# A change to a kernel

A Trainium2 kernel in Tile. Each change is traced through the code before it is run; then its result is given, and at the end why.

## The inputs

From the reference program:

~~~python
D_MODEL = 1024
BATCH = 1
SEQ = 128
DEPTH = 2
DEC_BATCH = 1
DEC_SEQ = 512
PAST_LEN = 128
GRID_W = 64
N_MIXERS = 2
N_FOURIER_LAYERS = (DEPTH + 1) // 2
N_NA_LAYERS = DEPTH // 2
N_HEADS = 16
HEAD_DIM = D_MODEL // N_HEADS
N_FOURIER_GROUPS = 8
FOURIER_GROUP_DIM = D_MODEL // N_FOURIER_GROUPS
WIN_ROWS_MAX = 8
WIN_COLS = 16
D_FF = 2816
N_MOD = 9
RMS_EPS = 1e-6
kernel_name = "hybrid_fnet_natten_macaron_step"
_drawn_inputs = setup_inputs
def setup_inputs(seed: int = 0) -> dict:
    key = jax.random.key(seed)
    ks = jax.random.split(key, 18)
    f32 = jnp.float32
    def nrm(k, shape, scale):
        return jax.random.normal(k, shape, f32) * scale
    return {
        "x_prompt": nrm(ks[0], (BATCH, SEQ, D_MODEL), 1.0),
        "x_sample": nrm(ks[1], (DEC_BATCH, DEC_SEQ, D_MODEL), 1.0),
        "cache_k": nrm(ks[2], (DEC_BATCH, N_NA_LAYERS, N_HEADS, PAST_LEN, HEAD_DIM), 1.0),
        "cache_v": nrm(ks[3], (DEC_BATCH, N_NA_LAYERS, N_HEADS, PAST_LEN, HEAD_DIM), 1.0),
        "c": nrm(ks[4], (DEC_BATCH, D_MODEL), 1.0),
        "c_ctx": nrm(ks[5], (D_MODEL,), 1.0),
        "w_mod": nrm(ks[6], (DEPTH, D_MODEL, N_MOD * D_MODEL), 0.5 * D_MODEL ** -0.5),
        "b_mod": nrm(ks[7], (DEPTH, N_MOD * D_MODEL), 0.01),
        "norm_pre": 1.0 + nrm(ks[8], (DEPTH, 3, D_MODEL), 0.02),
        "norm_post": 1.0 + nrm(ks[9], (DEPTH, 3, D_MODEL), 0.02),
        "ffn_w1": nrm(ks[10], (DEPTH, 2, D_MODEL, 2 * D_FF), D_MODEL ** -0.5),
        "ffn_w2": nrm(ks[11], (DEPTH, 2, D_FF, D_MODEL), D_FF ** -0.5),
        "four_w_in": nrm(ks[12], (N_FOURIER_LAYERS, D_MODEL, D_MODEL), D_MODEL ** -0.5),
        "four_w_out": nrm(ks[13], (N_FOURIER_LAYERS, D_MODEL, D_MODEL), D_MODEL ** -0.5),
        "na_w_qkv": nrm(ks[14], (N_NA_LAYERS, D_MODEL, 3 * D_MODEL), D_MODEL ** -0.5),
        "na_w_out": nrm(ks[15], (N_NA_LAYERS, D_MODEL, D_MODEL), D_MODEL ** -0.5),
        "na_rpb": nrm(ks[16], (N_NA_LAYERS, N_HEADS, 2 * WIN_ROWS_MAX - 1, 2 * WIN_COLS - 1), 0.02),
    }
def setup_inputs(seed=0):
    import zlib
    import numpy as np
    out = dict(_drawn_inputs(seed))
    spreads = {}
    factors = {'b_mod': 2.987, 'norm_post': 5.421, 'na_rpb': 8.0}
    for name, (base, spread) in spreads.items():
        noise = np.random.default_rng([zlib.crc32(name.encode()), seed]).standard_normal(out[name].shape)
        drawn = base * np.exp(spread * noise) if base else spread * noise
        out[name] = __import__('jax').numpy.asarray(drawn.astype(out[name].dtype))
    for name, factor in factors.items():
        out[name] = (out[name] * factor).astype(out[name].dtype)
    return out
~~~

## The kernel

This version passes the check below. Parts that the changes do not touch are left out, as marked.

~~~python
from contextlib import ExitStack
from functools import partial
import numpy as np
import concourse.bacc as bacc
import concourse.bass as bass
import concourse.tile as tile
from concourse import mybir
from concourse.bass_utils import run_bass_kernel_spmd
from concourse.masks import make_identity
F32 = mybir.dt.float32
F32R = mybir.dt.float32r
AF = mybir.ActivationFunctionType
ALU = mybir.AluOpType
PSUM = bass.MemoryType.PSUM
P = 128
D = 1024
NCH = D // P
LAT = 512
CTX = 128
TOK = LAT + CTX
HALF = TOK // 2
DEPTH = 2
DFF = 2816
NF = DFF // P
HEADS = 16
HD = 64
QUADS = 4
GRID_W = 64
ROWS = 8
WIN = 16
GROUP = 128
EPS = 1e-6
MASKED = -1e30
UNIT = 1024
NWU = 6
NRAW = 4
NBLK = 20
SLICES = ((0, 4), (4, 8), (8, 12), (12, 16), (16, 22))
FAST = range(4, NF)
LATE = (NF - 2, NF - 1)
BEHIND = (36, 12, 28, 32, 12, 8)
BANKS = {"main": 4, "score": 2, "turn": 1, "sum": 1}
TEMPS = {"square": (2, TOK), "total": (2, TOK), "rms": (2, 3 * P), "left": (4, 384), "right": (3, 384)}
SEGS = (
# ... lines 45 to 47 left out
SPAN = ((0, HALF), (HALF, TOK))
BOTH = ((0, 0), (1, 0), (0, 1), (1, 1))
BM = 896
KL = 640
QUERY_SEGS = (((0, HALF, 64),), ((HALF, 448, HALF + 64), (448, LAT, 0)))
KEY_SEGS = (((0, P, P), (P, HALF, 3 * P)), ((HALF, 384, HALF + 256), (384, LAT, 0)))
BLOCK_KEYS = (slice(0, 3), slice(3, 0, -1), slice(2, 5), slice(0, 5, 2))
BLOCK_BIAS = (slice(0, 5, 2), slice(3, 6), slice(4, 7), slice(3, 6))
TAKEN = (
# ... lines 57 to 61 left out
ORDER = (1, 2, 0, 3, "c")
QKV_ORDER = [("q", 0), ("k", 0), ("q", 1), ("k", 1), ("v0", 1), ("v1", 1), ("v0", 0), ("v1", 0), ("v0", 1), ("v1", 1)]
# ... lines 64 to 67 left out
QKV = list(dict.fromkeys(QKV_ORDER))
def queries(pair, p0):
    return pair[0][:, p0 * LAT : (p0 + 1) * LAT]
class Hidden:
    def __init__(self, block, quads):
        self.new, self.quads, self.blocks = block, quads, {}
    def block(self, part, c, half):
        key = (part, c // 4, half) if self.quads else (part, c // 2)
        if key not in self.blocks:
            self.blocks[key] = self.new(F32R).rearrange("p (c t) -> p c t", c=4 if self.quads else 2)
        return self.blocks[key]
    def at(self, part, c, half, n=1):
        b = self.block(part, c, half)
        if self.quads:
            return b[:, c % 4 : c % 4 + n, :]
        lo, hi = SPAN[half]
        return b[:, c % 2 : c % 2 + n, lo:hi]
    def chunk(self, c, half):
        return self.at(0, c, half)[:, 0, :], self.at(1, c, half)[:, 0, :]
    def tokens(self, part, c, a, b):
        return self.block(part, c, 0)[:, c % 2, a:b]
class Kernel:
    def __init__(self, ctx, tc, io, subs=6):
        self.tc, self.nc, self.io, self.subs = tc, tc.nc, io, subs
        pool = lambda name, bufs, **k: ctx.enter_context(tc.tile_pool(name=name, bufs=bufs, **k))
        self.keep = pool("keep", 1)
        self.raw = pool("raw", NRAW)
        self.wts = pool("wts", NWU)
# ... lines 96 to 114 left out
    def name(self, what):
        self.serial += 1
        return f"{what}_{self.serial}"
    def bank(self, kind="main"):
        return self.psum.tile([P, 512], F32, tag=kind, name=self.name(kind), bufs=BANKS[kind])
    def temp(self, kind):
        n, width = TEMPS[kind]
        return self.tmp.tile([P, width], F32, tag=kind, name=self.name(kind), bufs=n)
    def ring(self, dt):
        return self.blkp.tile([P, 2 * TOK], dt, tag="blk", name=self.name("ring"))
    def col(self, n):
        return self.small.tile([P, n], F32, tag=f"col{n}", name=self.name("col"))
    def raw_tile(self, src, width=UNIT):
        t = self.raw.tile([P, UNIT], F32, tag="raw", name=self.name("raw"))[:, :width]
        self.nc.sync.dma_start(out=t, in_=src)
        return t
    def unit(self, i, ahead=3):
        while self.sent <= min(i + ahead, len(self.units) - 1):
            self.split_done[self.sent] = self.send(*self.units[self.sent])
            self.sent += 1
        return self.split_done[i]
    def send(self, kind, src):
        nc, two, one = self.nc, slice(512, UNIT), slice(0, 512)
        at = slice(0, UNIT)
# ... lines 139 to 141 left out
        elif kind == "sums":
            up, gate = self.raw_tile(src), self.fast["gate"]
            raw = self.raw.tile([P, UNIT], F32, tag="raw", name=self.name("sums"))
# ... lines 145 to 158 left out
        else:
            hi, lo = (self.wts.tile([P, UNIT], F32R, tag=tag, name=self.name(tag))[:, :n] for tag in ("hi", "lo"))
# ... lines 161 to 167 left out
    def mix(self):
        raw = self.mixed.pop(0)
        hi, lo = (self.ring(F32R)[:, :UNIT] for _ in range(2))
        self.split(hi, lo, raw)
        return hi, lo
    def behind(self, n=1):
        for _ in range(n):
            if self.background:
                self.background.pop(0)()
    def split(self, hi, lo, src):
        a = self.nc.scalar.activation(hi, src, AF.Copy)
        return a, self.nc.vector.tensor_tensor(lo, src, hi.bitcast(F32), op=ALU.subtract)
    def behind_of(self, *instructions):
        stack = ExitStack()
        for i in instructions:
            stack.enter_context(self.tc.issue_after(i.ins))
        return stack
    def mm3(self, out, whi, wlo, xhi, xlo, start, stop, more=False):
        mm = partial(self.nc.tensor.matmul, skip_group_check=True) if more else self.nc.tensor.matmul
        mm(out, whi, xhi, start=start, stop=False)
        mm(out, whi, xlo, start=False, stop=False)
        self.latest = mm(out, wlo, xhi, start=False, stop=stop)
        self.tick(3 * 0.46 * max(256, out.free_size()))
    def tick(self, ns):
        self.now += ns
        for half in (0, 1):
            while self.side[half] and self.side[half][0] <= self.now:
                self.step(half)
        while self.woven and self.due <= self.now:
            self.due += self.pace
            self.woven.pop(0)()
    def step(self, half):
        due, gen = self.side[half]
        wait = next(gen, None)
        self.side[half] = None if wait is None else (max(due, 0) + wait, gen)
    def launch(self, half, gen, wait):
        assert self.side[half] is None
        self.normed[half] = [False, False]
        self.side[half] = (self.now + wait, gen)
    def finish(self, half):
        while self.side[half]:
            self.step(half)
    def proj(self, w, at, half, ktiles=NCH, kind="main"):
        ps = self.bank(kind)
        for k in range(ktiles):
            a = at(k)
            self.mm3(ps[:, :HALF], w[0][:, a : a + P], w[1][:, a : a + P], *self.h.chunk(k, half), k == 0, k == ktiles - 1)
        return ps
    def multi(self, ws, half):
        pss = [self.bank() for _ in ws]
        for k in range(NCH):
            a = k * P
            for w, ps in zip(ws, pss):
                self.mm3(ps[:, :HALF], w[0][:, a : a + P], w[1][:, a : a + P], *self.h.chunk(k, half),
                         k == 0, k == NCH - 1)
        return pss
    def setup(self):
        nc, io, keep = self.nc, self.io, self.keep
        self.y = keep.tile([P, NCH, TOK], F32, name="y")
        self.wide = keep.tile([P, 2, D], F32, name="wide")
        self.vec = keep.tile([P, DEPTH * 120], F32, name="vec")
        self.sk = keep.tile([P, NCH, 2], F32, name="sk")
        self.mod = keep.tile([P, DEPTH, 2, 72], F32, name="mod")
        self.coef = keep.tile([P, DEPTH, 3, 3, 2, NCH], F32, name="coef")
        self.ones = keep.tile([P, P], F32, name="ones")
        self.ident = keep.tile([P, P], F32, name="ident")
        self.mean = keep.tile([P, 1], F32, name="mean")
        self.power = keep.tile([P, 3], F32, name="power")
        self.junk = keep.tile([P, D], mybir.dt.bfloat16, name="junk")
        nc.vector.memset(self.ones, 1.0)
        nc.vector.memset(self.mean, 1.0 / D)
        nc.vector.memset(self.power, -0.5)
        nc.vector.memset(self.mod, 0.0)
        make_identity(nc, self.ident)
# ... lines 242 to 246 left out
    def begin(self):
# ... lines 248 to 255 left out
        for idx in (1, 0):
            out = ps[:, idx * 256 : (idx + 1) * 256]
            for k in range(NCH):
                raw = self.wts.tile([P, UNIT], F32, tag=("hi", "lo")[k % 2], name=self.name("first"))
                load = nc.sync.dma_start(out=raw, in_=io["w_mod_k"][idx, k])
                for j in range(4):
                    self.latest = nc.tensor.matmul(out[32 * j : 32 * j + 32], self.conds[:, k, :],
                                                   raw[:, j * 256 : (j + 1) * 256], start=k == 0, stop=k == NCH - 1)
                if idx == 1 and k in (3, 5, 7):
                    next(chain)
                if idx == 0 and k == 4:
                    self.unit(0, 0)
            with self.tc.high_priority():
# ... lines 269 to 313 left out
    def new_x(self, n):
        self.xs[n] = [self.ring(F32).rearrange("p (c t) -> p c t", c=2) for _ in range(NCH // 2)]
    def xpair(self, n, c, half):
        lo, hi = SPAN[half]
        return self.xs[n][c // 2][:, :, lo:hi]
    def bias_of(self, layer, idx):
        a = layer * 120 + idx * NCH
        return self.vec[:, a : a + NCH]
    def gain_of(self, layer, sub, post):
        a = layer * 120 + 72 + (24 if post else 0) + sub * NCH
        return self.vec[:, a : a + NCH]
    def gemv(self, raw, layer, j, conds=(0, 1)):
        for cond in conds:
            last = self.nc.vector.scalar_tensor_tensor(
                out=self.junk, in0=raw, scalar=1.0, in1=self.wide[:, cond, :],
                op0=ALU.mult, op1=ALU.mult, accum_out=self.mod[:, layer, cond, j : j + 1])
        return last
# ... lines 331 to 346 left out
    def pair(self, tile, c, half, n=2):
        lo, hi = SPAN[half]
        return tile[:, c : c + n, lo:hi]
    def sum_square(self, acc, src):
        nc = self.nc
        if acc is None:
            acc = self.temp("total").rearrange("p (c t) -> p c t", c=2)
            nc.scalar.activation(acc, src, AF.Square)
            return acc
        sq = self.temp("square").rearrange("p (c t) -> p c t", c=2)
        self.squared = nc.scalar.activation(sq, src, AF.Square)
        nc.vector.tensor_tensor(acc, acc, sq, op=ALU.add)
        return acc
    def weigh(self, layer, sub, half, m, acc):
        if m % 2:
            acc = self.sum_square(acc, self.pair(self.y, m - 1, half))
            for i in (m - 1, m):
                for s, e, cond in SEGS[half]:
                    y = self.y[:, i, s:e]
                    self.nc.scalar.activation(y, y, AF.Copy, scale=self.coef[:, layer, sub, 2, cond, i : i + 1])
        return acc
    def weigh_last(self, layer, sub, half, m, acc, ps):
        nc = self.nc
        lo, hi = SPAN[half]
# ... lines 371 to 381 left out
    def inverse_rms(self, acc, root=2200, fold=1800):
# ... lines 383 to 393 left out
        with in_turn():
            for i, part in enumerate(acc):
                for j, t in enumerate(cuts):
                    self.meant = nc.tensor.matmul(ps[:, j : j + 1], part[:, t : t + P], self.mean, start=i == j == 0 or len(acc) == 1,
                                     stop=i == len(acc) - 1, skip_group_check=len(acc) > 1)
        col = self.col(3)
        with high():
            self.summed = nc.vector.tensor_scalar_add(col, ps[:, :3], EPS)
            nc.gpsimd.tensor_tensor(col, col, self.power, op=ALU.pow)
        yield root
        ps, other = self.bank("sum"), self.bank("turn") if final else None
        with in_turn():
            for bank, (j, t) in ((p, cut) for p in (ps, other) if p is not None for cut in enumerate(cuts)):
                self.spread = nc.tensor.matmul(bank[:, t : t + P], col[:, j : j + 1].to_broadcast([P, P]), self.ident,
                                               start=True, stop=True)
        r = self.temp("rms")[:, :HALF]
# ... lines 410 to 415 left out
    def pre(self, layer, sub, half, acc=None, fold=1800):
# ... lines 417 to 426 left out
        for c in range(0, NCH, 2):
            with high() if c == 0 else ExitStack():
                t = self.pair(self.y, c, half)
                nc.vector.tensor_tensor(t, self.xpair(n, c, half), rb.to_broadcast([P, 2, HALF]), op=ALU.mult)
                for i in (c, c + 1):
                    for s, e, cond in SEGS[half]:
# ... lines 433 to 436 left out
                        else:
                            nc.scalar.activation(t, t, AF.Identity, bias=k[:, 0], scale=k[:, 1])
                self.ready = self.split(h.at(0, c, half, 2), h.at(1, c, half, 2), self.pair(self.y, c, half))
            yield 2200
    def post(self, layer, sub, half, acc, last):
        nc = self.nc
        lo, hi = SPAN[half]
        r = yield from self.inverse_rms(acc, 2800 if half and sub != 1 else 2200)
        if type(r) is tuple:
            self.leave(layer * 3 + sub + 1, half, *r)
            return
        acc = None
        for c in range(0, NCH, 2):
            with self.tc.high_priority() if c == NCH - 2 else ExitStack():
# ... lines 451 to 456 left out
                else:
                    acc = self.sum_square(acc, x)
            yield 1800 if half and sub != 1 else 2500
        yield 1000
        self.normed[half][0] = True
        return acc
    def leave(self, n, half, ps, r, other):
        nc = self.nc
        lo, hi = SPAN[half]
# ... lines 466 to 468 left out
        def times(engine, c, rb):
            t = self.pair(self.y, c, half)
            engine.tensor_tensor(t, t, rb[:, :HALF].unsqueeze(1).to_broadcast([P, 2, HALF]), op=ALU.mult)
            return t
        t = times(nc.vector, 4, ps)
        pss = [self.bank() for _ in range(2)]
        for what in (x(4), t):
            for i, p in enumerate(pss):
                with self.behind_of(self.meant):
                    nc.tensor.matmul(p[:, :HALF], self.ident, what[:, i, :], start=what is not t, stop=what is t)
        for engine, c, rb in ((nc.vector, 0, ps), (nc.gpsimd, 2, r), (nc.vector, 6, ps)):
# ... lines 480 to 485 left out
    def ffn(self, layer, which, base, boundary):
# ... lines 487 to 491 left out
        def hidden(f, v, half):
            lo, hi = SPAN[half]
            self.hid = self.split(g[f][:, 0, lo:hi], g[f][:, 1, lo:hi], v[:, :HALF])
        def w1(fs, half):
# ... lines 496 to 499 left out
            if len(fs) == 1 or n == half == 0:
                for f in fs:
                    for j in range(2):
                        w = self.unit(base + self.w1_at[f] + j)
                        with self.tc.issue_after(self.latest.ins):
                            pss.append(self.proj(w, lambda k: k * P, half, kind="score" if f == 2 else "main"))
            else:
                pss = self.multi([self.unit(base + self.w1_at[f] + j) for f in fs for j in range(2)], half)
# ... lines 508 to 516 left out
        def part(i, k):
            return sums[i][0][:, k, :], sums[i][1][:, k, :]
        def combine(step):
            if step == 0:
                if n:
                    self.spilled = [self.dram.tile([P, 2 * TOK], F32, tag=f"spill{c}", name=self.name("spill"))
# ... lines 523 to 541 left out
        def product(f, ps, unit, at, x, start):
            w = mixes[f] if unit is None else self.unit(base + self.w1_at[f] + unit)
            for k in range(4):
                a = at + k * P
                self.mm3(ps, w[0][:, a : a + P], w[1][:, a : a + P], *x(k), start and k == 0, k == 3, not start)
        def w1_fast(f):
            g[f] = self.ring(F32R).rearrange("p (a t) -> p a t", a=2)
            late = f in LATE
            a, q = (self.temp("left")[:, :HALF] for _ in range(2))
            s, v = (self.temp("right")[:, :HALF] for _ in range(2))
            x, y, z = (self.bank(kind)[:, :HALF] for kind in ("main", "score", "main"))
            product(f, x, 0, 0, lambda k: self.h.chunk(k, 0), True)
            with high():
# ... lines 555 to 575 left out
        def one(f, a, unit):
            w = self.bank()[:, :HALF]
            product(f, w, unit, 0, lambda k: part(1, k), True)
            with high():
                tt(a, a, w, op=ALU.add)
            return w
        def two(f, a, q, w, unit, at):
            product(f, w, unit, at, lambda k: self.h.chunk(4 + k, 1), False)
            with high():
                nc.vector.scalar_tensor_tensor(out=q, in0=w, scalar=-1.0, in1=q, op0=ALU.mult, op1=ALU.subtract)
                nc.scalar.activation(q, q, AF.Silu)
                tt(a, a, q, op=ALU.mult)
                hidden(f, a, 1)
        def tail(f):
            a, q = kept[f]
            two(f, a, q, one(f, a, None), None, 512)
        acc = [None, None]
        seeded = {}
        def seed(s, half, m):
            lo, hi = SPAN[half]
            ps = seeded[s, half, m] = self.bank()
            with self.tc.high_priority():
                nc.scalar.activation(ps[:, :HALF], self.y[:, m, lo:hi], AF.Copy)
        def w2_part(ps, s, half, m, fs):
            f0, f1 = SLICES[s]
            lo, hi = SPAN[half]
            for f in fs:
                u, a = self.w2_tile(s, m, f - f0)
                w = self.unit(base + u)
                self.mm3(ps[:, :HALF], w[0][:, a : a + P], w[1][:, a : a + P],
                         g[f][:, 0, lo:hi], g[f][:, 1, lo:hi], f == f0 and s == 0, f == f1 - 1, s > 0)
        def w2(s, half, m):
            f0, f1 = SLICES[s]
            lo, hi = SPAN[half]
            fs = range(f0, f1)
            if f1 == NF and half == m == 0:
                with self.behind_of(*self.hid):
                    for i in range(2):
                        w2_part(seeded[s, half, i], s, half, i, fs[:-1])
            ps = seeded.pop((s, half, m), None) or self.bank()
            w2_part(ps, s, half, m, fs[-1:] if f1 == NF and half == 0 and m < 2 else fs)
            if f1 == NF and half and n == self.subs - 1 and m >= NCH - 2:
                acc[half] = self.weigh_last(layer, 2 * which, half, m, acc[half], ps)
                return
# ... lines 620 to 623 left out
        passed = done = 0
        adds = [(a[0], half, a[1]) for op, a, half in self.ffn_plan if op == "w2" and a[0]]
        for op, a, half in self.ffn_plan:
            if op == "w2" and a[0]:
                while adds and len(seeded) < 2 and adds[0][0] == a[0]:
                    seed(*adds.pop(0))
            if op == "w1":
# ... lines 631 to 656 left out
    def plan_ffn(self):
        plan = []
        for half in (0, 1):
            for i, fs in enumerate(((0, 1), (2,), (3,))):
                plan += [("w1", fs, half)]
                if half:
                    plan += [("combine", step, None) for step in ((), (0, 1), (2, 3))[i]]
        due = 0
        for f in FAST:
            plan += [("fast", f, None)]
            if f == SLICES[due][1]:
                for m in range(NCH):
                    plan += [("w2", (due, m), 0), ("w2", (due, m), 1)]
                due += 1
        plan += [("mix", f, None) for f in LATE]
        plan += [("x", None, None)]
        for half in (0, 1):
            if half == 1:
                plan += [("tail", f, None) for f in LATE]
            plan += [("w2", (due, m), half) for m in range(NCH)]
            plan += [("end", None, half)]
        self.ffn_plan = plan
        self.ffn_units, self.w1_at, self.w2_at = [], {}, {}
        for op, v, half in plan:
            if op == "fast":
                self.w1_at[v] = len(self.ffn_units)
                self.ffn_units += [("gate", v, 0), ("sums", v, 1)]
                self.ffn_units += [(kind, None, None) for kind in (("u2",) if v in LATE else ("up", "all"))]
            elif op == "w1":
                for f in v:
                    if f not in self.w1_at:
                        self.w1_at[f] = len(self.ffn_units)
                        self.ffn_units += [("w1", f, 0), ("w1", f, 1)]
            elif op == "w2" and v[0] not in self.w2_at:
                self.w2_at[v[0]] = len(self.ffn_units)
                f0, f1 = SLICES[v[0]]
                self.ffn_units += [("w2", f0, j) for j in range(f1 - f0)]
    def w2_tile(self, s, m, i):
        t = m * (SLICES[s][1] - SLICES[s][0]) + i
        return self.w2_at[s] + t // 8, t % 8 * P
# ... lines 697 to 719 left out
    def square_units(self, name):
        self.units += [("block" if m >= NWU else "plain", self.io[name][m]) for m in range(NCH)]
    def out_proj(self, layer, base, boundary, rest=None):
        nc = self.nc
        acc = [None, None]
        order = [(m, h) for h in (0, 1) for m in range(NCH)]
        early = {}
        if rest:
            for k in range(NCH):
                if k == NCH - 1:
                    rest()
                for m, half in order[:4]:
                    if k == 0:
                        early[m, half] = self.bank()
                    w, a = self.unit(base + m), k * P
                    self.mm3(early[m, half][:, :HALF], w[0][:, a : a + P], w[1][:, a : a + P],
                             *self.h.chunk(k, half), k == 0, k == NCH - 1)
        for m, half in order:
            lo, hi = SPAN[half]
            ps = early.get((m, half)) or self.proj(self.unit(base + m), lambda k: k * P, half)
            y = self.y[:, m, lo:hi]
            nc.scalar.activation(y, ps[:, :HALF], AF.Copy)
            acc[half] = self.weigh(layer, 1, half, m, acc[half])
            if layer == 0 and half == 0 and m < 6:
                self.behind()
            if m == NCH - 1:
                boundary(half, acc[half])
    def fourier(self, base, boundary):
# ... lines 748 to 770 left out
        def zero(g0):
            ps = self.bank("sum")
            nc.tensor.matmul(ps[:, :8], cos, self.y[:, g0 : g0 + 4, 0 : LAT + 1 : LAT], start=True, stop=True)
            c = self.col(8)
            v = ps[:, :8].rearrange("p (g t) -> p g t", t=2)
            cc = c.rearrange("p (g t) -> p g t", t=2)
            nc.scalar.activation(cc[:, :, 0], v[:, :, 0], AF.Copy, scale=LAT ** -0.5)
            nc.scalar.activation(cc[:, :, 1], v[:, :, 1], AF.Copy, scale=CTX ** -0.5)
            for i in range(4):
                first[g0 + i] = (c[:, 2 * i : 2 * i + 1], c[:, 2 * i + 1 : 2 * i + 2])
# ... lines 781 to 789 left out
                    fold(m0, nc.vector)
                    self.behind(3)
        even_w, odd_w = self.unit(base + NCH), self.unit(base + NCH + 1)
        vs = {}
        def channels(g):
            if g % 4 == 0:
                zero(g)
            lat, more = odd[g]
            u = self.y[:, g, :]
            v = self.ring(F32R)
            ps = self.bank("score")
            for t in range(2):
                nc.tensor.matmul(ps[:, t * P : (t + 1) * P], u[:, 4 + t * P : 4 + (t + 1) * P], cos, start=True, stop=True)
                nc.tensor.matmul(ps[:, (2 + t) * P : (3 + t) * P], lat[:, t * P : (t + 1) * P], sin, start=True, stop=True)
            pc = self.bank("turn")
            nc.tensor.matmul(pc[:64, :P], u[:, LAT + 1 : LAT + 65], cos, start=True, stop=True)
            nc.tensor.matmul(pc[64:127, :P], more[:, :63], sin, start=True, stop=True)
            self.split(v[:, :512], v[:, 512:1024], ps)
            x = self.temp("right")
            nc.scalar.activation(x[:127, :P], pc[:127, :P], AF.Copy)
            self.tick(1308)
            vs[g] = v, x
        def positions(g):
            v, x = vs.pop(g)
            hi, lo = v[:, :512], v[:, 512:1024]
            pa, pb = self.bank(), self.bank()
            for ps, w, n, at in ((pa, even_w, 258, 0), (pb, odd_w, 256, 256)):
                for t in range(2):
                    vt = slice(at + t * P, at + (t + 1) * P)
                    ws = slice(t * n, (t + 1) * n)
                    self.mm3(ps[:, :n], hi[:, vt], lo[:, vt], w[0][:, ws], w[1][:, ws], t == 0, t == 1)
            nc.tensor.matmul(pa[:, 384:512], x[:127, :P], ctx[:127], start=True, stop=True)
            f, fc = first[g]
            y, a = self.y[:, g, :], self.temp("left")
            nc.scalar.activation(a[:, :257], pa[:, :257], AF.Identity, bias=f)
            nc.scalar.activation(h.tokens(0, g, LAT, TOK), pa[:, 384:512], AF.Identity, bias=fc)
            nc.vector.tensor_tensor(y[:, 4:260], a[:, :256], pb[:, :256], op=ALU.add)
            nc.vector.tensor_tensor(y[:, 260:LAT][:, ::-1], a[:, 4:256], pb[:, 4:256], op=ALU.subtract)
            nc.vector.tensor_tensor(y[:, 1:4][:, ::-1], a[:, 1:4], pb[:, 1:4], op=ALU.subtract)
            nc.vector.tensor_copy(y[:, :1], a[:, 256:257])
            nc.vector.scalar_tensor_tensor(out=h.tokens(1, g, LAT, TOK), in0=pa[:, 384:512], scalar=fc,
                                           in1=h.tokens(0, g, LAT, TOK).bitcast(F32), op0=ALU.add, op1=ALU.subtract)
            self.split(h.tokens(0, g, 0, LAT), h.tokens(1, g, 0, LAT), y[:, :LAT])
        channels(0)
        for g in range(NCH):
            if g + 1 < NCH:
                channels(g + 1)
            positions(g)
        self.out_proj(0, base + NCH + 2, boundary)
    def weave(self, parts, ns):
        assert not self.woven
        self.woven = parts
        self.pace = ns / max(1, len(parts))
        self.due = self.now + self.pace
    def flush(self):
        while self.woven:
            self.woven.pop(0)()
    def attention(self, base, boundary):
        nc, io = self.nc, self.io
        self.cache = [self.ring(F32)[:, :D] for _ in range(2)]
        for i in range(2):
            nc.sync.dma_start(out=self.cache[i], in_=io["cache"][:, i])
        at = {key: base + n for n, key in enumerate(QKV_ORDER)}
        early = {key: base + QKV_ORDER.index(key) for key in QKV_ORDER}
        pairs, values, ctx_qk = {}, {}, {}
        def open_pair(c):
            pairs[c] = tuple(self.ring(F32R) for _ in range(3))
        sides = [(slice(64 * p0, 64 * p0 + 64), slice(64 - 64 * p0, 128 - 64 * p0)) for p0 in range(2)]
        def ctx_of(c):
            if c not in ctx_qk:
                ctx_qk[c] = self.temp("rms")
            return ctx_qk[c]
        def query(c, half, ps):
            qs = [queries(pairs[c], p0) for p0 in range(2)]
            base = SPAN[half][0]
            for lo, hi, to in QUERY_SEGS[half]:
                for p0, (rows, other) in enumerate(sides):
                    nc.scalar.activation(qs[p0][rows, to : to + hi - lo], ps[rows, lo - base : hi - base], AF.Copy,
                                         scale=HD ** -0.5)
            if half:
                for p0, (rows, other) in enumerate(sides):
                    q = ctx_of(c)[:, p0 * P : (p0 + 1) * P]
                    nc.gpsimd.memset(q[other], 0.0)
                    nc.scalar.activation(q[rows], ps[rows, LAT - HALF : HALF], AF.Copy, scale=HD ** -0.5)
            for lo, hi, to in QUERY_SEGS[half]:
                for p0, (rows, other) in enumerate(sides):
                    q = qs[p0][:, to : to + hi - lo]
                    nc.vector.scalar_tensor_tensor(out=q[other], in0=ps[rows, lo - base : hi - base], scalar=HD ** -0.5,
                                                   in1=q[rows].bitcast(F32), op0=ALU.mult, op1=ALU.subtract)
        def cached(c):
            for p0, (rows, other) in enumerate(sides):
                cache = self.cache[0][rows, c * P : (c + 1) * P]
                k = pairs[c][1 + p0][rows]
                nc.scalar.activation(k[:, 2 * P : 3 * P], cache, AF.Copy)
                nc.gpsimd.tensor_tensor(k[:, KL + 2 * P : KL + 3 * P], cache, k[:, 2 * P : 3 * P].bitcast(F32),
                                        op=ALU.subtract)
        def key(c, half, ps):
            ks = pairs[c][1:]
            base = SPAN[half][0]
            for lo, hi, to in KEY_SEGS[half]:
                for p0, (rows, other) in enumerate(sides):
                    nc.scalar.activation(ks[p0][rows, to : to + hi - lo], ps[rows, lo - base : hi - base], AF.Copy)
            for lo, hi, to in KEY_SEGS[half]:
                for p0, (rows, other) in enumerate(sides):
                    nc.vector.tensor_tensor(ks[p0][rows, KL + to : KL + to + hi - lo], ps[rows, lo - base : hi - base],
                                            ks[p0][rows, to : to + hi - lo].bitcast(F32), op=ALU.subtract)
            if half:
                kx = ctx_of(c)[:, 2 * P :]
                nc.vector.tensor_copy(kx, ps[:, LAT - HALF : HALF])
                nc.sync.dma_start(out=io["k_out"][c], in_=kx)
        def double(c):
            with self.tc.high_priority():
                for p0, (rows, other) in enumerate(sides):
                    k = pairs[c][1 + p0]
                    nc.vector.tensor_copy(k[other], k[rows])
        def qk(c):
            open_pair(c)
            cached(c)
            for which, put in (("k", key), ("q", query)):
                for half in (0, 1):
                    ps = self.proj(self.unit(at[which, c]), lambda kk: kk * P, half)
                    with self.tc.high_priority():
                        put(c, half, ps)
                if which == "k":
                    double(c)
        def v_out(quad, t, ps):
            for i, v in enumerate(values[quad]):
                nc.vector.tensor_copy(v[:, t, :], ps[:, i * P : (i + 1) * P])
                if t == 4:
                    nc.sync.dma_start(out=io["v_out"][2 * quad + i], in_=v[:, t, :])
        def v_tiles(quad, ts, at=at, bank="main"):
            if quad not in values:
                kind = ("total", "square")[quad % 2]
                values[quad] = [self.temp(kind).rearrange("p (t d) -> p t d", t=5) for _ in range(2)]
            w = [self.unit(at["v0", quad]), self.unit(at["v1", quad])]
            for t in ts:
                ps = self.bank(bank)
                for kk in range(NCH):
                    a = [self.h.tokens(part, kk, t * P, (t + 1) * P) for part in range(2)]
                    ww = w[kk // 4]
                    ws = slice((kk % 4) * 256, (kk % 4) * 256 + 256)
                    self.mm3(ps[:, :256], a[0], a[1], ww[0][:, ws], ww[1][:, ws], kk == 0, kk == NCH - 1)
                v_out(quad, t, ps)
        def products(jobs, half=None):
            todo = []
            for job in jobs:
                if job[0] == "v":
                    quad, t = job[1:]
                    todo.append((self.bank("score"), [self.unit(early["v0", quad]), self.unit(early["v1", quad])], t))
                else:
                    todo.append((self.bank(), self.unit(early[job]), None))
            for k in range(NCH):
                for ps, w, t in todo:
                    if t is None:
                        a = k * P
                        self.mm3(ps[:, :HALF], w[0][:, a : a + P], w[1][:, a : a + P], *self.h.chunk(k, half),
                                 k == 0, k == NCH - 1)
                    else:
                        a = [self.h.tokens(part, k, t * P, (t + 1) * P) for part in range(2)]
                        ws = slice((k % 4) * 256, (k % 4) * 256 + 256)
                        self.mm3(ps[:, :256], *a, w[k // 4][0][:, ws], w[k // 4][1][:, ws], k == 0, k == NCH - 1)
            def put(part=slice(None)):
                with self.tc.high_priority():
                    for job, (ps, w, t) in list(zip(jobs, todo))[part]:
                        if t is None:
                            {"q": query, "k": key}[job[0]](job[1], half, ps)
                        else:
                            v_out(job[1], t, ps)
            return put
        steps = self.attend(pairs, ctx_qk, values)
        period = lambda c: [part for step in steps[5 * c : 5 * c + 5] for part in step]
        qk_ns, v_ns = 4 * 8 * 3 * 147.0, 8 * 3 * 118.0
        self.finish(0)
        for c in (0, 1):
            open_pair(c)
        put = products([("q", 0), ("k", 0), ("q", 1), ("k", 1)], 0)
        for quad in (1, 0):
            while not self.normed[1][1 - quad]:
                self.step(1)
            if quad == 0:
                with self.behind_of(self.summed, self.squared):
                    put(slice(2))
            v_tiles(quad, (0, 1), early, "score")
        self.finish(1)
        with self.behind_of(*self.ready):
            for c in (0, 1):
                cached(c)
            put(slice(2, 4))
        with self.behind_of(self.latest):
            put = products([("k", 0), ("q", 0), ("v", 0, 3), ("v", 0, 4)], 1)
        put(slice(1))
        double(0)
        put(slice(1, None))
        v_tiles(0, (2,), early, "score")
        plan = {0: (1, (2, 3, 4)), 2: (2, (0, 1)), 3: (2, (2, 3, 4)), 4: (3, (0, 1)), 5: (3, (2, 3, 4))}
        for c in range(NCH - 1):
            quad, ts = plan.get(c, (0, ()))
            self.weave(period(c), (qk_ns if c else qk_ns / 2) + len(ts) * v_ns)
            if c in (3, 5):
                v_tiles(quad, ts)
            if c:
                qk(c + 1)
            else:
                for which, put in (("k", key), ("q", query)):
                    ps = self.proj(self.unit(early[which, 1]), lambda kk: kk * P, 1)
                    with self.tc.high_priority():
                        put(1, 1, ps)
                    if which == "k":
                        double(1)
            if ts and c not in (3, 5):
                v_tiles(quad, ts)
            self.flush()
        def parts_of(c):
            for half in (0, 1):
                self.split(self.h.at(0, c, half), self.h.at(1, c, half), self.pair(self.y, c, half, 1))
        for c in range(NCH - 2):
            parts_of(c)
        steps[5 * NCH - 4].append(partial(parts_of, NCH - 2))
        self.weave([part for step in steps[5 * NCH - 5 :] for part in step], 9000)
        def rest():
            self.flush()
            parts_of(NCH - 1)
        self.out_proj(1, base + len(QKV_ORDER), boundary, rest)
    def attend(self, pairs, ctx_qk, v):
        nc, io = self.nc, self.io
        state = {}
        def softmax(w, key, L, mx, src, sign):
            sm = self.col(1)
            nc.scalar.activation(L[:, :w], src, AF.Exp, bias=mx, scale=sign, accum_out=sm)
            nc.vector.reciprocal(sm, sm)
            state[key] = L, sm, w
        def scores(c, b, p0):
            if b == ORDER[0]:
                state["bm", p0] = self.raw_tile(io["bias"][2 * c + p0], BM)
            tiles = lambda x: x.rearrange("p (c t) -> p c t", t=P)
            ps = self.bank("score")
            o = tiles(ps[:, :384])
            q = queries(pairs[c], p0)[:, b * P : (b + 1) * P]
            for part in range(2):
                k = tiles(pairs[c][1 + p0])[:, 5 * part : 5 * part + 5]
                nc.tensor.matmul(o, q, k[:, BLOCK_KEYS[b]], start=part == 0, stop=part == 1)
            L = self.temp("left")
            mx = self.col(1)
            nc.vector.tensor_tensor_reduce(out=tiles(L), in0=o, in1=tiles(state["bm", p0])[:, BLOCK_BIAS[b]],
                                           scale=-1.0, scalar=3e38, op0=ALU.add, op1=ALU.min, accum_out=mx)
            softmax(384, (c, b, p0), L, mx, L, -1.0)
        def ctx_scores(c, b, p0):
            ps = self.bank("score")
            qk = ctx_qk[c]
            nc.tensor.matmul(ps[:, :P], qk[:, p0 * P : (p0 + 1) * P], qk[:, 2 * P :], start=True, stop=True)
            L = self.temp("left")
            mx = self.col(1)
            nc.vector.tensor_reduce(out=mx, in_=ps[:, :P], axis=mybir.AxisListType.X, op=ALU.max)
            nc.vector.tensor_scalar_mul(mx, mx, -1.0)
            softmax(P, (c, b, p0), L, mx, ps[:, :P], 1.0)
        def scale(c, b):
            for p0 in range(2):
                L, sm, w = state[c, b, p0]
                nc.scalar.activation(L[:, :w], L[:, :w], AF.Copy, scale=sm)
        def turn(c, b, p0):
            L, sm, w = state.pop((c, b, p0))
            spare = p0 and blocks.index((c, b)) < 5 * NCH - 6
            pt = self.bank("main" if spare else "turn")
            for i in range(w // P):
                nc.tensor.transpose(pt[:, i * P : (i + 1) * P], L[:, i * P : (i + 1) * P], self.ident)
            ptb = self.temp("right")
            nc.scalar.activation(ptb[:, :w], pt[:, :w], AF.Copy)
            state["t", c, b, p0] = ptb
        def take(c, b):
            ptb = [state.pop(("t", c, b, p0)) for p0 in range(2)]
            cache_v = self.cache[1][:, c * P : (c + 1) * P]
            if b in (ORDER[0], "c"):
                state["o"] = self.bank("sum")
            taken = ((0, 0, P, ((0, 4),)),) if b == "c" else TAKEN[b]
            for at, q0, nq, tiles in taken:
                for n, (i, k) in enumerate(tiles):
                    for p0 in range(2):
                        ds = slice(64 * p0, 64 * p0 + 64)
                        nc.tensor.matmul(state["o"][ds, q0 : q0 + nq],
                                         cache_v[:, ds] if k is None else v[c // 2][c % 2][:, k, ds],
                                         ptb[p0][:, i * P + at : i * P + at + nq], start=n == 0,
                                         stop=n == len(tiles) - 1)
            if b == ORDER[-2]:
                nc.vector.tensor_copy(self.y[:, c, :LAT], state["o"])
            if b == "c":
                nc.vector.tensor_copy(self.y[:, c, LAT:], state["o"][:, :P])
        blocks = [(c, b) for c in range(NCH) for b in ORDER]
        steps = []
        for n in range(len(blocks) + 2):
            parts = []
            if 1 <= n <= len(blocks):
                parts.append(partial(scale, *blocks[n - 1]))
            if n < len(blocks):
                c, b = blocks[n]
                parts += [partial(ctx_scores if b == "c" else scores, c, b, p0) for p0 in range(2)]
            if n >= 2:
                parts.append(partial(take, *blocks[n - 2]))
            if 1 <= n <= len(blocks):
                parts += [partial(turn, *blocks[n - 1], p0) for p0 in range(2)]
            if n < 35 and n % 3 == 0:
                parts.append(self.behind)
            steps.append(parts)
        return steps
    def run(self):
        nc = self.nc
        self.list_units()
        self.setup()
        self.begin()
        for layer in range(DEPTH):
            for idx in range(9):
                if layer == 0 and idx < 2:
                    continue
                for f in range(NCH):
                    def job(layer=layer, idx=idx, f=f):
                        j = idx * NCH + f
                        self.gemv(self.raw_tile(self.io["w_mod_t"][layer, j]), layer, j)
                        if f == NCH - 1:
                            self.coefs(layer, idx)
                    self.background.append(job)
        for n in range(self.subs):
            layer, sub = divmod(n, 3)
            def chain(half, acc, n=n):
                last = n == self.subs - 1
                acc = yield from self.post(*divmod(n, 3), half, acc, last)
                if not last:
                    yield from self.pre(*divmod(n + 1, 3), half, acc)
            def boundary(half, acc, chain=chain):
                self.launch(half, chain(half, acc), 2000)
            self.h = self.hs[n]
            if sub == 1:
                self.xs[n + 1] = self.xs[n]
            if sub != 1:
                self.ffn(layer, sub // 2, self.bases[n], boundary)
            elif layer == 0:
                self.fourier(self.bases[n], boundary)
            else:
                self.attention(self.bases[n], boundary)
        assert self.subs < DEPTH * 3 or not self.background
        for half in (0, 1):
            self.finish(half)
def host_inputs(x_prompt, x_sample, cache_k, cache_v, c, c_ctx, w_mod, b_mod, norm_pre, norm_post,
                ffn_w1, ffn_w2, four_w_in, four_w_out, na_w_qkv, na_w_out, na_rpb):
    as_np = lambda a: np.asarray(a)
    cont = np.ascontiguousarray
    f32 = np.float32
    out = {}
    lat = as_np(x_sample).reshape(ROWS, GRID_W, D).transpose(1, 0, 2).reshape(LAT, D)
    x = np.concatenate([lat, as_np(x_prompt).reshape(CTX, D)], axis=0)
    out["x"] = cont(x.T.reshape(NCH, P, TOK).transpose(1, 0, 2))
    conds = np.stack([as_np(c).reshape(D), as_np(c_ctx).reshape(D)], axis=0)
    out["conds"] = cont(conds.reshape(2, NCH, P).transpose(2, 1, 0))
    out["cond_rows"] = conds
    vec = [np.concatenate([as_np(b_mod)[i].reshape(72, P), as_np(norm_pre)[i].reshape(24, P),
                           as_np(norm_post)[i].reshape(24, P)], axis=0) for i in range(DEPTH)]
    out["vec"] = cont(np.concatenate(vec, axis=0).T)
    wm = as_np(w_mod)
    out["w_mod_t"] = cont(wm.transpose(0, 2, 1).reshape(DEPTH, 72, P, D))
    out["w_mod_k"] = cont(wm[0][:, : 2 * D].reshape(NCH, P, 2, D).transpose(2, 0, 1, 3))
    w1 = as_np(ffn_w1).reshape(DEPTH, 2, NCH, P, 2, NF, P)
    out["w1"] = cont(w1.transpose(0, 1, 5, 4, 3, 2, 6).reshape(DEPTH, 2, NF, 2, P, UNIT))
    w2 = as_np(ffn_w2).reshape(DEPTH, 2, NF, P, NCH, P)
    parts = []
    for f0, f1 in SLICES:
        t = w2[:, :, f0:f1].transpose(0, 1, 4, 2, 3, 5).reshape(DEPTH, 2, f1 - f0, 8, P, P)
        parts.append(t.transpose(0, 1, 2, 4, 3, 5).reshape(DEPTH, 2, f1 - f0, P, UNIT))
    out["w2"] = cont(np.concatenate(parts, axis=2))
    square = lambda w, n: w.reshape(NCH, P, n, P).transpose(2, 1, 0, 3).reshape(n, P, UNIT)
    out["four_in"] = cont(square(as_np(four_w_in)[0], NCH))
    out["four_out"] = cont(square(as_np(four_w_out)[0], NCH))
    out["na_out"] = cont(square(as_np(na_w_out)[0], NCH))
    qkv = as_np(na_w_qkv)[0]
    wq, wk = (square(qkv[:, i * D : (i + 1) * D], NCH) for i in range(2))
    wv = qkv[:, 2 * D :].reshape(2, 4, P, 4, 256).transpose(3, 0, 2, 1, 4).reshape(4, 2, P, UNIT)
    out["qkv"] = cont(np.stack([{"q": wq, "k": wk, "v0": wv[:, 0], "v1": wv[:, 1]}[kind][j] for kind, j in QKV]))
    ck = as_np(cache_k)[0, 0].reshape(NCH, 2, CTX, HD).transpose(1, 3, 0, 2).reshape(P, D)
    cv = as_np(cache_v)[0, 0].transpose(1, 0, 2).reshape(CTX, D)
    out["cache"] = cont(np.stack([ck, cv], axis=1))
    rpb = as_np(na_rpb)[0]
    bm = np.full((HEADS, P, BM), MASKED, f32)
    bm[:, :, 512:640] = 0.0
    for qi in range(P):
        row = qi % ROWS
        end = (48, (0,), 56 + qi // ROWS) if qi < 64 else (0, (256,), qi // ROWS - 8)
        for key0, tiles, col in (end, (0, (640, 384), 8 + qi // ROWS), (0, (640, 768), 8 + qi // ROWS)):
            start = min(max(col - WIN // 2, 0), GRID_W - WIN)
            for kc in range(start, start + WIN):
                tile_, at = divmod((kc - key0) * ROWS, P)
                at += tiles[tile_]
                bm[:, qi, at : at + ROWS] = rpb[:, 7 - row : 15 - row, kc - col + WIN - 1]
    out["bias"] = bm
    n = np.arange(LAT)
    pos = (n % ROWS) * GRID_W + n // ROWS
    wave = lambda fn, a, b, n: fn(2 * np.pi * (np.outer(a, b) % n) / n) / np.sqrt(n)
    small = np.zeros((P, 3, P))
    ch = np.arange(GROUP)
    small[:, 0], small[:, 1] = wave(np.cos, ch, ch, GROUP), wave(np.sin, ch, ch, GROUP)
    p = np.arange(CTX)
    small[:64, 2] = wave(np.cos, np.arange(1, 65), p, CTX)
    small[64:127, 2] = -wave(np.sin, np.arange(1, 64), p, CTX)
    out["dft_small"] = small.reshape(P, 384).astype(f32)
    even, odd = pos[4:260], pos[np.r_[0:4, 8:260]]
    sums = wave(np.cos, even, pos[np.r_[4:260, 0, 0]], LAT)
    diffs = -wave(np.sin, odd, pos[4:260], LAT)
    big = np.zeros((2, P, UNIT))
    big[0, :, :516] = sums.reshape(2, P, 258).transpose(1, 0, 2).reshape(P, 516)
    big[1, :, :512] = diffs.reshape(2, P, 256).transpose(1, 0, 2).reshape(P, 512)
    out["dft"] = big.astype(f32)
    return out
OUTS = {"x_out": (P, NCH, TOK), "k_out": (NCH, P, CTX), "v_out": (NCH, CTX, P)}
def host_outputs(r):
    x = r["x_out"].transpose(1, 0, 2).reshape(D, TOK).T
    y_prompt = x[LAT:].reshape(1, CTX, D)
    y_sample = x[:LAT].reshape(GRID_W, ROWS, D).transpose(1, 0, 2).reshape(1, LAT, D)
    new_k = r["k_out"].reshape(HEADS, HD, CTX).transpose(0, 2, 1).reshape(1, 1, HEADS, CTX, HD)
    new_v = r["v_out"].reshape(NCH, CTX, 2, HD).transpose(0, 2, 1, 3).reshape(1, 1, HEADS, CTX, HD)
    return tuple(np.ascontiguousarray(a) for a in (y_prompt, y_sample, new_k, new_v))
def build(arrays, subs=6):
    nc = bacc.Bacc("TRN2", target_bir_lowering=False, num_devices=1, dynamic_dma_scratch_size=1024)
    io = {k: nc.dram_tensor(f"in_{k}", a.shape, mybir.dt.from_np(a.dtype), kind="ExternalInput").ap()
          for k, a in arrays.items()}
    for k, s in OUTS.items():
        io[k] = nc.dram_tensor(k, s, F32, kind="ExternalOutput").ap()
    with tile.TileContext(nc) as tc, ExitStack() as ctx:
        Kernel(ctx, tc, io, subs).run()
    return nc
def kernel(**inputs):
    arrays = host_inputs(**inputs)
    nc = build(arrays)
    r = run_bass_kernel_spmd(nc, [{f"in_{k}": a for k, a in arrays.items()}], core_ids=[0])
    return host_outputs(r.results[0])
~~~

## The check

Each version is built for the chip and then run in the instruction-level simulator with its race detector on. The run must end, and the outputs must be finite and agree with the reference within bounds. A version can fail by a data race, a semaphore race, a deadlock, NaN or inf, wrong values, a read of memory that it has not written, or a refusal by the build. The simulator fills memory that was never written with NaN and refuses most reads of bytes that still belong to an earlier tile. Tile gives a tile its slot at its first write; tiles of one tag take their slots in the order in which the code first writes them, while other ready work may be reordered; a deadlock over slots is found when the kernel is built.

## Change 1, to the kernel above

~~~diff
--- before.py
+++ after.py
@@ -977,11 +977,14 @@
             put(slice(2, 4))
         with self.behind_of(self.latest):
             put = products([("k", 0), ("q", 0), ("v", 0, 3), ("v", 0, 4)], 1)
+        with self.behind_of(*self.ready):
+            nc.scalar.activation(self.col(1), self.power[:, :1], AF.Exp)
         put(slice(1))
         double(0)
         put(slice(1, None))
         v_tiles(0, (2,), early, "score")
-        plan = {0: (1, (2, 3, 4)), 2: (2, (0, 1)), 3: (2, (2, 3, 4)), 4: (3, (0, 1)), 5: (3, (2, 3, 4))}
+        v_tiles(1, (2,))
+        plan = {0: (1, (3, 4)), 2: (2, (0, 1)), 3: (2, (2, 3, 4)), 4: (3, (0, 1)), 5: (3, (2, 3, 4))}
         for c in range(NCH - 1):
             quad, ts = plan.get(c, (0, ()))
             self.weave(period(c), (qk_ns if c else qk_ns / 2) + len(ts) * v_ns)
@@ -1086,7 +1089,7 @@
                 parts.append(partial(take, *blocks[n - 2]))
             if 1 <= n <= len(blocks):
                 parts += [partial(turn, *blocks[n - 1], p0) for p0 in range(2)]
-            if n < 35 and n % 3 == 0:
+            if 2 < n < 38 and n % 3 == 0:
                 parts.append(self.behind)
             steps.append(parts)
         return steps
~~~

### Trace

1. The hunks in order.
   - Hunk 1a adds an `Exp` on ScalarE from `self.power[:, :1]` into a new `self.col(1)` (tag `col1`), inside `behind_of(*self.ready)`.
   - Hunk 1b adds `v_tiles(1, (2,))` with default `at` and bank `"main"`. `plan[0]` shrinks from tiles (2, 3, 4) to (3, 4).
   - Hunk 2 moves `behind` from n = 0, 3, ..., 33 to n = 3, 6, ..., 36.

2. Are the bytes of the new `Exp` written? `nc.vector.memset(self.power, -0.5)` in setup fills all three columns, and the printed pow uses them only as an input. The result is exp(-0.5), about 0.61, and finite. Operands are [P, 1] fp32 in SBUF, legal for ScalarE. The tile is never read, so its release depends on its writer alone. It comes before the softmax columns of the same tag and holds no slot against them.

3. Does `behind_of(*self.ready)` make a cycle? `self.ready` is the pair returned by `split` in `pre`, and it was already passed this way a few lines earlier, after `self.finish(1)`. The edge runs from a later instruction to an earlier one, so edges alone make none. Replacing the active table set is not a value hazard: by the Trainium skill's account of activation tables, the compiler back end loads a set before each activation that needs it.

4. Tile coverage for quad 1. Tiles 0 and 1 come from the `early` call, 2 from the new call, 3 and 4 from `plan[0]`. Each is written once. `values[1]` exists already, so no new temp is taken. Token range 256:384 crosses both halves of `self.h`. Half 1 was completed by `self.finish(1)`, and `v_tiles(0, (2,))` just before reads the same range. The first `take` that reads them is at c = 2, after all five tiles.

5. Can the new call deadlock over weight slots? By the printed `QKV_ORDER`, early indices are q0 0, k0 1, q1 2, k1 3, v(1) 4 and 5, v(0) 6 and 7; `at` gives v(1) 8 and 9. Units 2 and 3 still have half-1 readers at c = 0, after the new call. Those readers take `"main"` banks, which must be first written after the new call's `"main"` bank. If units 8 and 9 needed the slots of 2 and 3, this would be a cycle.

6. Follow the six `hi`/`lo` slots, supposing all plain. Units 0 to 5 fill them. Units 4 and 5 are finished by `v_tiles(1, (0, 1), early, "score")`, so 6 and 7 take their slots. `products(..., 1)` is the last reader of 0 and 1, freeing slots for 8 and 9 before the new call. `v_tiles(0, (2,))` then frees those of 6 and 7 for 10 and 11. Should 6 and 7 be of the `block` kind, 8 and 9 take the slots of 4 and 5, which is no tighter. Neither case needs 2 or 3. The kinds in `list_units` are left out.

7. Prefetch moves too: `unit(9)` now sends through unit 12 before the c = 0 projections. Unit 12 may wait for unit 3, read last by the k1 projection, while holding one of four `raw` slots. The two bias tiles of c = 0 fit beside it. The k1 projection takes its `"main"` bank before any woven `turn`, and depends on no later raw tile. Its completion lets unit 12 split, so the chain ends.

8. PSUM: `"main"` has four banks. The two half-1 products are evacuated by the `put` calls ahead of the new tile, and `v_out` evacuates the new tile by VectorE copies. Matmul width is 256 fp32, within one bank. `weave` runs afterwards, so no woven part lands in the new call.

9. Does moving `behind` lose a job? Old trips 0 to 33 number 12; new trips 3 to 36 number 12, matching `BEHIND[4]` = 12. The 128 jobs still equal the sum of `BEHIND`. Before attention 108 are due: 56 of layer 0 and 52 of layer 1, so attention does the rest of idx 6 and all of idx 7.

10. The trip at n = 36 lies in `steps[5 * NCH - 5 :]`, woven into `out_proj`. `rest()` calls `self.flush()` at k = 7, before any `boundary`, so the idx 7 `coefs` call precedes the next sublayer's `pre`. At that point two bias tiles, possibly one waiting weight load, and the gemv tile fit four `raw` slots. The gemv reads only its own raw tile and `wide`, so it ends alone.

11. Weighing: no certain fault appears. The riskiest access is the new read of units 8 and 9 while 2 and 3 are still live. It is closed by `products([("k", 0), ("q", 0), ...], 1)` being the last reader of 0 and 1. The residue is a slot cycle through the unseen unit kinds. The forecast is a pass.

Verdict before the run: it passes the check (chance of passing: 86 in 100).

### Result

The version passed the check. It also gave the right result on a Trainium2 chip.

## Why change 1 passed

A near version deadlocked:

~~~text
DeadlockException: Deadlock detected!
Tile hi_2241_15876 (needed by I-15878, InstActivation from kernel.py::161) is waiting for a slot of tag 'hi' of pool 'wts' (bufs=6); all of that tag's slots are held by hi_2173_15404, hi_2177_15437, hi_2182_15475, hi_2229_15855, hi_2233_15862, hi_2237_15869.
Tile raw_2270_16118 (needed by I-16119, InstDMACopy from kernel.py::129) is waiting for a slot of tag 'raw' of pool 'raw' (bufs=4); all of that tag's slots are held by raw_2240_15874, raw_2253_16012, raw_2256_16018, raw_2267_16112.
[cut]
~~~

From that version to this one:

~~~diff
--- before.py
+++ after.py
@@ -984,5 +984,5 @@
         put(slice(1, None))
         v_tiles(0, (2,), early, "score")
-        v_tiles(1, (2,), early, "main")
+        v_tiles(1, (2,))
         plan = {0: (1, (3, 4)), 2: (2, (0, 1)), 3: (2, (2, 3, 4)), 4: (3, (0, 1)), 5: (3, (2, 3, 4))}
         for c in range(NCH - 1):
~~~

The fragile place is the added `v_tiles(1, (2,))`. Its default `at=at` reads the second copies of quad 1's weights, units 8 and 9. Units 4 and 5 therefore end with `v_tiles(quad, (0, 1), early, "score")` at `quad` 1, and their slots can go to units 6 and 7, which the same loop needs at `quad` 0.

The near version passed `early`, so 4 and 5 were read again after `products(..., 1)`. The message shows six held `hi` tiles and `hi_2241_15876` waiting. The serials likely name them. The last three holders and the waiter are four apart, as one bank plus raw, hi and lo per job of the first `products` would give. The holders are then units 0 to 5 and the waiter is unit 6.

Units 0 and 1 cannot free a slot first. Their last readers stand under `behind_of(self.latest)`, behind the last matmul of `v_tiles(0, (0, 1), ...)`, which needs unit 6. Units 2 and 3 are last read at `c` = 0, and 4 and 5 by the added call. All of these come later: their `main` banks are first written after those of the second `products`, which stand behind that same matmul.

The deciding rule, from the code and the message: a later weight must not need a slot whose holder's last reader is ordered behind that weight's first reader. The `raw` line is likely a consequence: `raw_2240_15874` is likely the load that fills the waiting tile.

The trace in hindsight. Step 6 decided it: "Units 4 and 5 are finished by `v_tiles(1, (0, 1), early, "score")`, so 6 and 7 take their slots." Step 11 ranks a different guard highest, the release of 0 and 1 for 8 and 9, and never tests a reread of 4 and 5, so the real risk is closed but not singled out.

Recounted: `BEHIND` sums to 128, 108 come before attention, and both old and new trips number 12.

Step 6 supposed plain units; the near message's `hi` tag likely confirms that for unit 6, so its `block` alternative falls away. The kinds of later units stay unprinted. The pass settles the slot doubts of steps 5 to 7 for this build.

To carry over. When an added call rereads weights held in rotating slots, find each held unit's new last reader and check that no weight needed earlier on the same engine, or behind an `issue_after` edge, waits for that slot.
